# A change to a kernel

A Trainium2 kernel in Tile. Each change is traced through the code before it is run; then its result is given, and at the end why.

## The inputs

From the reference program:

~~~python
D_MODEL = 1024
BATCH = 1
SEQ = 512
DEPTH = 1
CHUNK = 64
Q_BLOCK = 128
EPS = 1e-6
DN_HEADS = 8
DN_DK = 128
DN_DV = 128
DN_CONV = 4
MLA_HEADS = 8
MLA_NOPE = 128
MLA_ROPE = 64
MLA_DV = 128
MLA_KV_RANK = 256
ROPE_THETA = 10000.0
D_FF = 2816
FFN_CONV = 3
DN_QK = DN_HEADS * DN_DK
DN_V = DN_HEADS * DN_DV
MLA_QD = MLA_HEADS * (MLA_NOPE + MLA_ROPE)
MLA_VD = MLA_HEADS * MLA_DV
IN_SPLITS = (DN_QK, DN_QK, DN_V, DN_V, DN_HEADS, DN_HEADS, MLA_QD, MLA_KV_RANK, MLA_ROPE, D_MODEL, D_MODEL)
D_IN = DN_QK * 2 + DN_V * 2 + DN_HEADS * 2 + MLA_QD + MLA_KV_RANK + MLA_ROPE + 2 * D_MODEL
PLE_DIM = 256
BRANCH_WIDTH = D_MODEL // 2
N_BRANCH = 4
SG_BLOCK = 128
SG_GROUPS = 4
SG_WIDTH = BRANCH_WIDTH
GLA_HEADS = 4
GLA_DK = 64
GLA_DV = BRANCH_WIDTH // GLA_HEADS
GLA_RANK = 16
GLA_TAU = 16.0
ATT_HEADS = 8
ATT_HD = BRANCH_WIDTH // ATT_HEADS
ATT_BAND = 9
MAX_REL = 256
REL_TABLE = CHUNK + MAX_REL
CONV_WIDTH = BRANCH_WIDTH
CONV_K = 31
D_FF_2 = 4 * D_MODEL
def setup_inputs(seed=0):
    out = dict(first_inputs(seed))
    for name, value in second_inputs(seed + 1).items():
        if name != "x":
            out[name + "_2"] = value
    return out
def setup_inputs(seed=0):
    import zlib
    import numpy as np
    out = dict(_drawn_inputs(seed))
    spreads = {}
    factors = {'norm1_w': 8.0,
     'dn_norm_w': 8.0,
     'mla_kv_norm_w': 8.0,
     'mla_w_uk': 3.143,
     'mla_q_norm_w': 8.0,
     'mla_k_norm_w': 8.0,
     'norm2_w': 7.398,
     'ffn_conv_b': 26.603,
     'sg_ln_g_2': 35.832,
     'sg_ln_b_2': 64.0,
     'gla_b_a_2': 16.563,
     'gla_norm_g_2': 31.984,
     'conv_dw_b_2': 70.896,
     'conv_ln_g_2': 200.0,
     'conv_ln_b_2': 200.0,
     'b_gate_2': 51.735,
     'norm3_g_2': 200.0,
     'b_ple_gate_2': 200.0,
     'norm1_g_2': 5.079,
     'sg_b_2': 25.296,
     'gla_w_a2_2': 4.927,
     'att_rel_bias_2': 31.533,
     'norm2_g_2': 8.0,
     'p_2': 8.0,
     'w_ple_gate_2': 8.0,
     'w_ple_2': 8.0}
    for name, (base, spread) in spreads.items():
        noise = np.random.default_rng([zlib.crc32(name.encode()), seed]).standard_normal(out[name].shape)
        drawn = base * np.exp(spread * noise) if base else spread * noise
        out[name] = __import__('jax').numpy.asarray(drawn.astype(out[name].dtype))
    for name, factor in factors.items():
        out[name] = (out[name] * factor).astype(out[name].dtype)
    return out
~~~

## The kernel

This version passes the check below. Parts that the changes do not touch are left out, as marked.

~~~python
from contextlib import ExitStack
import numpy as np
import concourse.bass as bass
import concourse.tile as tile
from concourse import mybir
F32 = mybir.dt.float32
F32R = mybir.dt.float32r
I32 = mybir.dt.int32
AF = mybir.ActivationFunctionType
ALU = mybir.AluOpType
AX = mybir.AxisListType
P = 128
T = 512
D = 1024
KD = 8
EPS = 1e-6
# ... lines 17 to 24 left out
VO = {}
# ... lines 26 to 48 left out
DNAMES = {_n for _n, _ in DCONSTS}
# ... lines 50 to 52 left out
def constants():
# ... lines 54 to 71 left out
    for h in range(2):
        for kind in range(2):
            for p in range(4):
                sel[64 + kind * 8 + 2 * p + h, h * 8 + kind * 4 + p] = 1.0
# ... lines 76 to 91 left out
def layout(i):
# ... lines 93 to 121 left out
    a["vecs"] = np.ascontiguousarray(np.concatenate([parts[n] for n, _ in VECS], axis=1))
# ... lines 123 to 129 left out
    a["w_dn"] = wtiles(w[:, :4096])
# ... lines 131 to 168 left out
def merge(*lists):
    items = []
    for pri, l in enumerate(lists):
        lo, hi, l = l if isinstance(l, tuple) else (0.0, 0.9 if pri == 0 else 1.0, l)
        for i, f in enumerate(l):
            items.append((lo + (hi - lo) * (i + 0.5) / len(l), pri, i, f))
    items.sort(key=lambda t: t[:3])
    for it in items:
        it[3]()
# ... lines 178 to 180 left out
def _body(ctx, tc, A):
    nc = tc.nc
    PS = bass.MemoryType.PSUM
    def pool(name, bufs=1, space=None, side="left"):
        if space is None:
            return tc.tile_pool(name=name, bufs=bufs, side=side, reuse_waits="tile")
        return tc.tile_pool(name=name, bufs=bufs, space=space, reuse_waits="tile")
# ... lines 188 to 201 left out
    def V(name, i=0, n=1):
        o, _ = VO[name]
# ... lines 204 to 206 left out
    before, group = [], []
# ... lines 208 to 212 left out
    def actf(func, **kw):
        if func not in (AF.Ln, AF.Exp):
            i = nc.scalar.activation(func=func, **kw)
            after(i, group)
            before.append(i)
            table[0] = None
            return i
        if table[0] is None:
            table[0] = tc.keep_in_program_order(nc.scalar.preload_act_table_set("natural_log_exp_and_others"))
            after(table[0], before)
            before.clear()
            group.clear()
        i = nc.scalar.activation(func=func, **kw)
        after(i, [table[0]])
        group.append(i)
        return i
    def acts(func, **kw):
        i = nc.scalar.activation(func=func, **kw)
        before.append(i)
        table[0] = None
        return i
    def rsqrt(pl, src, n, scale, bias):
# ... lines 235 to 237 left out
        nc.vector.tensor_scalar(out=a, in0=src, scalar1=scale, scalar2=bias, op0=ALU.mult, op1=ALU.add)
# ... lines 239 to 241 left out
        for _ in range(3):
# ... lines 243 to 246 left out
    def split_by(src, s, hi, lo):
        nc.scalar.activation(out=hi, in_=src, func=AF.Copy, scale=s)
        nc.vector.scalar_tensor_tensor(out=lo, in0=src, scalar=s, in1=hi.bitcast(F32), op0=ALU.mult, op1=ALU.subtract)
    def split(src, hi, lo):
        nc.scalar.activation(out=hi, in_=src, func=AF.Copy)
        nc.vector.tensor_tensor(out=lo, in0=src, in1=hi.bitcast(F32), op=ALU.subtract)
    def wload(src, kt, n):
        sp = SP[0]
        raw = sp.tile([P, CH], F32, tag="raw", name="raw", bufs=2)
        hi = sp.tile([P, CH], F32R, tag="hi", name="hi")
        lo = sp.tile([P, CH], F32R, tag="lo", name="lo")
        m = kt * n
        nc.sync.dma_start(out=raw[:, :m].rearrange("p (k c) -> p k c", k=kt), in_=src)
        split(raw[:, :m], hi[:, :m], lo[:, :m])
        return (hi[:, :m].rearrange("p (k c) -> p k c", k=kt), lo[:, :m].rearrange("p (k c) -> p k c", k=kt))
    def mm3(ps, wh, wl, xh, xl, start, stop):
        nc.tensor.matmul(ps, wh, xh, start=start, stop=False)
        nc.tensor.matmul(ps, wh, xl, start=False, stop=False)
        nc.tensor.matmul(ps, wl, xh, start=False, stop=stop)
    PSM = [None]
    def proj(w, xs, kt=KD, m=P, k0=0, ps=None, start=True, stop=True):
        xh, xl = xs
        wh, wl = w if isinstance(w, tuple) else wload(w, kt, m)
        if ps is None:
            ps = PSM[0].tile([P, T], F32, tag="mm", name="mm")
        o = ps if m == P else ps[:m]
        for k in range(kt):
            mm3(o, wh[:, k], wl[:, k], xh[:, k0 + k], xl[:, k0 + k],
                start and k == 0, stop and k == kt - 1)
        return ps
    def ada_steps(pl):
# ... lines 278 to 280 left out
        def one(j):
            if j % 4 == 0:
                st["am"] = pl.tile([P, 4, 2], F32, tag="am", name="am", bufs=2)
            for jj in (j, j + 1):
                for q in range(2):
                    raw = pl.tile([P, T], F32, tag="adraw", name="adraw", bufs=2)
                    qs = slice(q * T, q * T + T)
                    nc.sync.dma_start(out=raw, in_=A["w_adaT"][8 + jj][:, qs])
                    nc.vector.tensor_tensor_reduce(out=raw, in0=raw, in1=cb[:, qs], scale=1.0, scalar=0.0,
                                                   op0=ALU.mult, op1=ALU.add, accum_out=st["am"][:, jj % 4, q:q + 1])
            if j % 4 == 2:
                o = mod[:, 14 + j:18 + j]
                nc.vector.tensor_tensor(out=o, in0=st["am"][:, :, 0], in1=st["am"][:, :, 1], op=ALU.add)
                nc.vector.tensor_tensor(out=o, in0=o, in1=V("b_ada", 14 + j, 4), op=ALU.add)
        st = {}
        return [lambda j=j: one(j) for j in range(0, 32, 2)]
    def rms_rstd(pl, pst, src, kt, n, eps_ap):
        ps = pst.tile([P, T], F32, tag="st", name="stps")
        acc = None
        for k in range(kt):
            sq = pl.tile([P, T], F32, tag="sq", name="sq", bufs=2)
            nc.scalar.activation(out=sq, in_=src(k), func=AF.Square)
# ... lines 303 to 318 left out
    PSM[0] = psx.enter_context(pool("psm", 2, PS))
    hp_ = actx.enter_context(pool("hp"))
    H2t = hp_.tile([P, 2, KD, T], F32R, name="H")
    H = (H2t[:, 0], H2t[:, 1])
# ... lines 323 to 325 left out
    PRE = {}
    with pool("st0", 4, PS) as pst, pool("w0", 1) as w0:
# ... lines 328 to 338 left out
        def rows(j, m):
            raw = w0.tile([P, 2, D], F32, tag="ad", name="ad2", bufs=6)
# ... lines 341 to 345 left out
        def cols_(c0, m):
            ps = pst.tile([P, T], F32, tag="st", name="adrow")
            for q in range(2):
                raw = w0.tile([P, 4, T], F32, tag="ad", name="ad4", bufs=6)
# ... lines 350 to 355 left out
            pc = pst.tile([P, T], F32, tag="st", name="adcol")
            for i in range(4):
                nc.tensor.matmul(pc[:, i:i + 1], row[:, i * P:i * P + P], C("ones")[0:1, 0:1], start=True, stop=True)
            nc.vector.tensor_tensor(out=mod[:, m:m + 4], in0=pc[:, 0:4], in1=V("b_ada", m, 4), op=ALU.add)
        def modulate(k0, k1):
            nc.vector.scalar_tensor_tensor(out=s1[:, k0:k1], in0=mod[:, 8 + k0:8 + k1], scalar=1.0,
                                           in1=V("norm1_w", k0, k1 - k0), op0=ALU.add, op1=ALU.mult)
            for k in range(k0, k1):
                nc.scalar.activation(out=X0[:, k], in_=X0[:, k], func=AF.Identity, scale=s1[:, k:k + 1],
                                     bias=mod[:, k:k + 1])
                split(X0[:, k], H[0][:, k], H[1][:, k])
        ss = pst.tile([P, T], F32, tag="st", name="ssx")
        for k in range(KD):
            sq = w0.tile([P, T], F32, tag="sq", name="sq", bufs=3)
            nc.scalar.activation(out=sq, in_=X0[:, k], func=AF.Square)
            nc.tensor.matmul(ss, C("ones"), sq, start=(k == 0), stop=(k == KD - 1))
        rstd = w0.tile([P, T], F32, name="rstd")
        actf(AF.Ln, out=rstd, in_=ss, scale=1.0 / D, bias=eps)
        actf(AF.Exp, out=rstd, in_=rstd, scale=-0.5)
        for k in range(KD):
            nc.vector.tensor_tensor(out=X0[:, k], in0=X0[:, k], in1=rstd, op=ALU.mult)
        cols_(T, 8)
        rows(0, 0)
        rows(2, 2)
        modulate(0, 4)
        cols_(0, 4)
        PRE[8] = wload(A["w_dn"][8], KD, P)
        PRE["misc"] = wload(A["w_misc"], KD, 80)
        for j in range(4, KD, 2):
            rows(j, 8 + j)
            modulate(j, j + 2)
    OA = oap.tile([P, KD, T], F32, tag="oab", name="OA")
    dctx = ExitStack()
    dA = dctx.enter_context(pool("dA"))
# ... lines 390 to 398 stand in the diff
    def small(name):
        return dB.tile([P, 8, 4], F32, name=name)
    beta, G, gc, egc, kds = small("beta"), small("G"), small("gc"), small("egc"), small("kds")
    eglA, eglB = small("eglA"), small("eglB")
    al, t1, t2 = small("al"), small("t1"), small("t2")
    ea = dB.tile([P, 4], F32, name="ea")
    bc4 = [P, 8, 4]
    mab = dA.tile([80, T], F32, tag="cacc", name="mab", bufs=2)
    def misc():
        mps = proj(PRE.pop("misc"), H, m=80)
        nc.scalar.activation(out=krraw, in_=mps[0:64], func=AF.Copy)
        nc.scalar.activation(out=mab[64:80], in_=mps[64:80], func=AF.Copy)
    def ab():
        aps = ppre.tile([P, T], F32, tag="pre", name="aps")
        selap = C("sel")
        for c in range(8):
            for h in range(2):
# ... lines 416 to 430 left out
    def decay():
        gps = ppre.tile([P, T], F32, tag="pre", name="gps")
        Gf = G.rearrange("p c e -> p (c e)")
        for n, lh in enumerate(("trit", "bdones", "onesA", "onesB")):
            nc.tensor.matmul(gps[:, n * 32:n * 32 + 32], C(lh), Gf, start=True, stop=True)
        def gv(n):
            return gps[:, n * 32:n * 32 + 32].rearrange("p (c e) -> p c e", e=4)
        nc.vector.tensor_copy(out=gc, in_=gv(0))
        actf(AF.Exp, out=egc, in_=gc)
        nc.vector.tensor_tensor(out=t1, in0=gv(1), in1=gc, op=ALU.subtract)
        actf(AF.Exp, out=kds, in_=t1)
        actf(AF.Exp, out=eglA, in_=gv(2))
        actf(AF.Exp, out=eglB, in_=gv(3))
    tri_b = C("tri").unsqueeze(1).to_broadcast([P, 8, 64])
    trin_b = C("trin").unsqueeze(1).to_broadcast([P, 8, 64])
    ATT = [dB.tile([P, 4, P], F32, name=f"att{n}") for n in range(4)]
    for t in ATT:
        nc.gpsimd.memset(t, 0.0)
    Cl16 = dA.tile([P, 4, P], F32, name="Cl16")
    Cl32 = dA.tile([P, 4, P], F32, name="Cl32")
    nc.gpsimd.memset(Cl16, 0.0)
# ... lines 452 to 459 stand in the diff
            nc.vector.scalar_tensor_tensor(out=acc[:, s:], in0=ps[:, :T - s], scalar=V("dn_conv", widx * 4 + 3 - s),
                                           in1=acc[:, s:], op0=ALU.mult, op1=ALU.add)
# ... lines 462 to 487 stand in the diff
            ssp = pst.tile([P, T], F32, tag="st", name="ssp")
            for s in range(4):
                kind, h = divmod(s, 2)
                sq = dA.tile([P, 8, 64], F32, tag="dsq", name="dsq", bufs=2)
                nc.scalar.activation(out=sq, in_=st["KQ"][:, :, s], func=AF.Square)
                for c in range(8):
                    nc.tensor.matmul(ssp[64 * h:64 * h + 64, kind * 8 + c:kind * 8 + c + 1], sq[:, c],
                                     C("ones", 0, 1), start=True, stop=True)
            a, r = rsqrt(dB, ssp[:, 0:16], 16, 1.0, EPS)
            rq = dB.tile([P, 8], F32, tag="rq", name="rq", bufs=2)
            egq = dB.tile([P, 8], F32, tag="egq", name="egq", bufs=2)
            rki = dB.tile([P, 8], F32, tag="rki", name="rki")
            bp = dB.tile([P, 8], F32, tag="bp", name="bp")
            kdp = dB.tile([P, 8], F32, tag="kdp", name="kdp")
            nc.vector.tensor_tensor(out=bp, in0=r[:, 0:8], in1=r[:, 0:8], op=ALU.mult)
            nc.vector.tensor_tensor(out=bp, in0=bp, in1=beta[:, :, p], op=ALU.mult)
            nc.vector.tensor_tensor(out=st["E"], in0=st["E"], in1=bp.unsqueeze(2).to_broadcast(bc), op=ALU.mult)
# ... lines 505 to 509 left out
        def estep():
            GT = dA.tile([P, 8, 64], F32, tag="dsq", name="GT", bufs=2)
            nc.vector.tensor_tensor(out=GT, in0=tri_b, in1=G[:, :, p].unsqueeze(2).to_broadcast(bc), op=ALU.mult)
            gb = pst.tile([P, T], F32, tag="st", name="gb")
            nc.tensor.matmul(gb, C("bdones"), GT.rearrange("p c t -> p (c t)"), start=True, stop=True)
            E = dA.tile([P, 8, 64], F32, tag="E", name="E")
# ... lines 516 to 521 left out
            st["kd"], st["ut"], st["wt"], st["U"], st["X"], st["kp"], st["vt"] = [], [], [], [], [], [], []
        def kkstep(b):
            KQ, E, Cc = st["KQ"], st["E"], st["C"]
            kk = ppre.tile([P, 4, P], F32, tag="pre", name="kk")
            for c4 in range(4):
                c = 4 * b + c4
                for h in range(2):
                    nc.tensor.matmul(kk[64 * h:64 * h + 64, c4].rearrange("p (a t) -> p a t", a=2),
                                     KQ[:, c, h], KQ[:, c, h::2], start=True, stop=True)
            cs = slice(4 * b, 4 * b + 4)
            at = ATT[(2 * p + b) % 4]
            nc.vector.tensor_tensor(out=Cc[:, cs], in0=kk[:, :, 0:64], in1=E[:, cs], op=ALU.mult)
            for h in range(2):
                r0 = 64 * h
                nc.vector.tensor_tensor(out=at[r0:r0 + 64, :, r0:r0 + 64], in0=kk[r0:r0 + 64, :, 64:128],
                                        in1=E[r0:r0 + 64, cs], op=ALU.mult)
            scr = A["scr"][p]
            for h in range(2):
                for q4 in range(4):
                    r0 = h * 64 + q4 * 16
                    q0 = (h * 4 + q4) * 8 + 4 * b
                    nc.sync.dma_start(out=scr[0, q0:q0 + 4].rearrange("c j i -> j c i"),
                                      in_=Cc[r0:r0 + 16, cs, q4 * 16:q4 * 16 + 16])
        def tk(b):
            tp = ppre.tile([P, 4, P], F32, tag="pre", name="tpk")
            for c4 in range(4):
                nc.tensor.transpose(tp[:, c4], st["KQ"][:, 4 * b + c4, 0:2].rearrange("p h t -> p (h t)"), C("ident"))
            kp = dA.tile([P, 4, P], F32, tag="kp", name="kp", bufs=2)
            kd = dB.tile([P, 4, P], F32, tag="kd", name="kd", bufs=3)
            nc.vector.tensor_tensor(out=kp, in0=tp, in1=egc[:, 4 * b:4 * b + 4, p].unsqueeze(2).to_broadcast([P, 4, P]),
                                    op=ALU.mult)
            for c4 in range(4):
                nc.scalar.activation(out=kd[:, c4], in_=tp[:, c4], func=AF.Copy, scale=st["kdp"][:, 4 * b + c4:4 * b + c4 + 1])
            st["kp"].append(kp)
            st["kd"].append(kd)
        def tv(b):
            tp = ppre.tile([P, 4, P], F32, tag="pre", name="tpv")
            for c4 in range(4):
                nc.tensor.transpose(tp[:, c4], st["vf"][:, 4 * b + c4].rearrange("p h t -> p (h t)"), C("ident"))
            vt = dA.tile([P, 4, P], F32, tag="vt", name="vt", bufs=2)
            nc.vector.tensor_tensor(out=vt, in0=tp, in1=st["rki"][:, 4 * b:4 * b + 4].unsqueeze(2).to_broadcast([P, 4, P]),
                                    op=ALU.mult)
            st["vt"].append(vt)
        def load_bk():
# ... lines 566 to 569 left out
        def subst(ks):
            BK, UK = st["BK"], st["UK"]
            for k in ks:
                w = 16 - k
                TK = dA.tile([64, 256], F32, tag="TK", name="TK")
                tk = TK[:, :k * w].rearrange("p (a b) -> p a b", a=k)
                nc.vector.tensor_tensor(out=tk, in0=BK[:, 0:k, k:k + 1].to_broadcast([64, k, w]),
                                        in1=UK[:, k:k + 1, k:16].to_broadcast([64, k, w]), op=ALU.mult)
                nc.vector.tensor_tensor(out=UK[:, 0:k, k:16], in0=UK[:, 0:k, k:16], in1=tk, op=ALU.subtract)
        def wback():
# ... lines 580 to 585 left out
            for b in range(2):
# ... lines 587 to 598 left out
                st["U"].append(U)
                st["X"].append(Xb)
        def bdmm(lh, rh):
            pp = ppre.tile([P, 4, P], F32, tag="pre", name="pp")
            for c4 in range(4):
                nc.tensor.matmul(pp[:, c4], lh[:, c4], rh[:, c4], start=True, stop=True)
            return pp
        def lvl_steps(b):
            cs = slice(4 * b, 4 * b + 4)
            t = {}
            def s0():
                Cc = st["C"]
                for g in range(4):
                    r0 = 32 * g
                    i0 = (r0 % 64) + 16
                    nc.scalar.activation(out=Cl16[r0:r0 + 16, :, r0 + 16:r0 + 32], in_=Cc[r0:r0 + 16, cs, i0:i0 + 16],
                                         func=AF.Copy)
                for h in range(2):
                    r0 = 64 * h
                    nc.scalar.activation(out=Cl32[r0:r0 + 32, :, r0 + 32:r0 + 64], in_=Cc[r0:r0 + 32, cs, 32:64],
                                         func=AF.Copy)
                t["P"] = dA.tile([P, 4, P], F32, tag="Pb", name="Pb")
                pp = bdmm(Cl16, st["X"][b])
                nc.scalar.activation(out=t["P"], in_=pp, func=AF.Copy)
            def s1():
                Xb = st["X"][b]
                pp = bdmm(st["U"][b], t["P"])
                nc.vector.tensor_tensor(out=Xb, in0=Xb, in1=pp, op=ALU.subtract)
            def s2():
                U = st["U"][b]
                pp = bdmm(t["P"], U)
                nc.vector.tensor_tensor(out=U, in0=U, in1=pp, op=ALU.subtract)
            def s3():
                t["P"] = dA.tile([P, 4, P], F32, tag="Pb", name="Pb2")
                pp = bdmm(Cl32, st["X"][b])
                nc.scalar.activation(out=t["P"], in_=pp, func=AF.Copy)
            def s5():
                pp = bdmm(st["U"][b], st["vt"][b])
                ut = dB.tile([P, 4, P], F32, tag="ut", name="ut", bufs=3)
                nc.scalar.activation(out=ut, in_=pp, func=AF.Copy)
                st["ut"].append(ut)
            def s6():
                pp = bdmm(st["kp"][b], st["U"][b])
                wt = dB.tile([P, 4, P], F32, tag="wt", name="wt", bufs=3)
                nc.scalar.activation(out=wt, in_=pp, func=AF.Copy)
                st["wt"].append(wt)
# ... lines 645 to 655 stand in the diff
            b, c4 = divmod(c, 4)
            if c == 0:
                st["o"] = dB.tile([P, 8, P], F32, tag="o", name="o")
                st["ss"] = dB.tile([P, 8], F32, tag="os", name="os", bufs=2)
                st["vn"] = st["ut"][0][:, 0]
                return
            S = st["S"]
            pw = pch.tile([P, P], F32, tag="c1", name="pw")
            for h in range(2):
                nc.tensor.matmul(pw[64 * h:64 * h + 64], st["wt"][b][:, c4, 64 * h:64 * h + 64], S[:, h],
                                 start=True, stop=True)
            vn = dB.tile([P, P], F32, tag="vn", name="vn", bufs=2)
            nc.vector.tensor_tensor(out=vn, in0=st["ut"][b][:, c4], in1=pw, op=ALU.subtract)
            st["vn"] = vn
            pc = pch.tile([P, 2, P], F32, tag="c2", name="pc")
            for h in range(2):
                nc.tensor.matmul(pc[64 * h:64 * h + 64, 1], st["KQ"][:, c, 2 + h], S[:, h], start=True, stop=True)
            st["pc"] = pc
        def update(c):
            b, c4 = divmod(c, 4)
# ... lines 676 to 691 stand in the diff
            nc.scalar.activation(out=o[:, c], in_=pc[:, 0], func=AF.Copy, scale=st["rq"][:, c:c + 1])
            if c > 0:
                nc.vector.scalar_tensor_tensor(out=o[:, c], in0=pc[:, 1], scalar=st["egq"][:, c:c + 1], in1=o[:, c],
                                               op0=ALU.mult, op1=ALU.add)
            junk = dB.tile([P, P], F32, tag="junk", name="junk")
            nc.scalar.activation(out=junk, in_=o[:, c], func=AF.Square, accum_out=st["ss"][:, c:c + 1])
        def post():
# ... lines 699 to 706 stand in the diff
                    sl = slice(256 * b, 256 * b + 256)
                    nc.vector.scalar_tensor_tensor(
# ... lines 709 to 728 stand in the diff
        g0 = [misc, ab, decay] if t == 0 else []
        if 1 <= t <= 4:
            pr, l0, l1 = pre_steps(t - 1)
        pj = proj_steps(t) if t < 4 else gate_steps("w_gdn", range(4 * (t - 4), 4 * (t - 4) + 4), GT4, g_alloc)
        if t >= 2:
# ... lines 734 to 741 stand in the diff
    PI = 3.1415925
    yg = rctx.enter_context(pool("yg2", 1, side="right"))
    mctx = ExitStack()
    def ya_step(m):
        yp = proj(A["w_out_dn"][m], (OAs[:, 0], OAs[:, 1]))
        g = GT4[m // 4][:, m % 4]
        nc.vector.scalar_tensor_tensor(out=g, in0=g, scalar=1.0, in1=yp, op0=ALU.add, op1=ALU.mult)
    mpx = ExitStack()
    pst = mpx.enter_context(pool("mst", 1, PS))
    psc = mpx.enter_context(pool("psc", 2, PS))
    ptp = mpx.enter_context(pool("ptp", 1, PS))
    pov = mpx.enter_context(pool("pov", 1, PS))
    m1 = mctx.enter_context(pool("m1"))
    ckh = m1.tile([P, 2, T], F32R, name="ckh")
    ckl = m1.tile([P, 2, T], F32R, name="ckl")
    cosT = m1.tile([P, T], F32, name="cosT")
    sinT = m1.tile([P, T], F32, name="sinT")
# ... lines 759 to 761 left out
    def rope(raw, wn, wsn, dst, pl):
# ... lines 763 to 766 left out
        nc.vector.scalar_tensor_tensor(out=dst, in0=raw, scalar=V(wn), in1=cosT, op0=ALU.mult, op1=ALU.mult)
        nc.vector.scalar_tensor_tensor(out=sw, in0=sw, scalar=V(wsn), in1=sinT, op0=ALU.mult, op1=ALU.mult)
        nc.vector.tensor_tensor(out=dst, in0=dst, in1=sw, op=ALU.add)
    with pool("m0") as m0:
# ... lines 771 to 787 left out
        for m in range(2):
            ps = proj(A["w_ckv"][m], H)
# ... lines 790 to 807 left out
    VT2 = kqp.tile([P, 2, 4, 2, P], F32, tag="KQ", name="VT2")
    MS = [dict() for _ in range(4)]
    def BLOCKS(sc, tr, pv):
        return [(sc, 0), (sc, 1), (tr, 0), (pv, 0), (tr, 1), (sc, 2), (pv, 1), (tr, 2), (sc, 3), (pv, 2), (tr, 3), (pv, 3)]
    def stageA(h):
        hp, hh = divmod(h, 2)
        st = MS[hp]
        rr = slice(64 * hh, 64 * hh + 64)
        def vstep():
            wh, wl = wload(A["w_uv"][hp], 2, 256)
            VT = VT2[:, hp % 2]
            for th in range(2):
                ps = PSM[0].tile([P, 2, 256], F32, tag="mm", name="vps")
# ... lines 821 to 829 left out
        def qrstep():
            qrr = m2.tile([P, T], F32, tag="qrr", name="qrr", bufs=1)
            ps = proj(A["w_qr"][hp], H)
# ... lines 833 to 846 left out
        def qstep():
            qps = proj(A["w_qn"][h], H)
            sq = squares(qps)
            nc.vector.tensor_tensor(out=sq[rr], in0=sq[rr], in1=st["qsq"][rr], op=ALU.add)
            s_ = pst.tile([P, T], F32, tag="st", name="mst")
# ... lines 852 to 860 left out
        def kstep():
            kps = proj(A["w_uk"][h], (ckh, ckl), kt=2)
            sq = squares(kps)
            nc.vector.tensor_tensor(out=sq[0:64], in0=sq[0:64], in1=ksq[0:64], op=ALU.add)
            s_ = pst.tile([P, T], F32, tag="st", name="mst")
# ... lines 866 to 874 left out
    def stageB(h):
        hp, hh = divmod(h, 2)
        st = MS[hp]
        rr = slice(64 * hh, 64 * hh + 64)
        def scores(qb):
# ... lines 880 to 884 left out
            mm3(sc[:, :W], qh[:, qs], ql[:, qs], kh[:, :W], kl[:, :W], True, False)
# ... lines 886 to 899 left out
        def trans(qb):
            N = P * (qb + 1)
            pm = st["pm", qb]
            tp = ptp.tile([P, T], F32, tag="tp", name="tp")
            for kb in range(qb + 1):
                nc.tensor.transpose(tp[:, kb * P:kb * P + P], pm[:, kb * P:kb * P + P], C("ident"))
            pT = m2.tile([P, T], F32, tag="pT", name="pT")
            nc.scalar.activation(out=pT[:, :N], in_=tp[:, :N], func=AF.Copy)
# ... lines 908 to 921 left out
    def gml(m):
        gp = proj(A["w_gml"][m], H)
        sgs[m] = yg.tile([P, T], F32, tag="sg", name="sg", bufs=3)
        acts(func=AF.Tanh, out=sgs[m], in_=gp, scale=0.5)
    for t in range(9):
# ... lines 927 to 931 left out
        merge(sb, sa, yf)
    mpx.close()
    mctx.close()
    with pool("mx") as mx_:
# ... lines 936 to 939 left out
        def yb(m):
            yp = proj(A["w_out_mla"][m], (OBs[:, 0], OBs[:, 1]))
# ... lines 942 to 966 left out
            ps = pst.tile([P, T], F32, tag="st", name="nps")
# ... lines 968 to 972 left out
        def xsplit(dst, k, g):
            nc.scalar.activation(out=dst[:, 0, k], in_=X[:, k], func=AF.Copy, scale=g)
            nc.vector.scalar_tensor_tensor(out=dst[:, 1, k], in0=X[:, k], scalar=g, in1=dst[:, 0, k].bitcast(F32),
# ... lines 976 to 983 left out
        for m in range(8):
            ps = proj(A["w_o"][m], (MXs[:, 0], MXs[:, 1]))
# ... lines 986 to 989 left out
    psm = PSM[0]
# ... lines 991 to 995 left out
    with pool("f2", 2) as f2, pool("fst", 1, PS) as pst:
        H2 = hx.tile([P, 2, KD, T], F32R, tag="H", name="H2")
# ... lines 998 to 1001 left out
        for q in range(2):
            wh, wl = wload(A["w_ple"][4 * q:4 * q + 4].rearrange("m p k c -> p m k c"), 8, P)
            for m4 in range(4):
                ps = psm.tile([P, T], F32, tag="mm", name="plps")
                for k in range(2):
                    mm3(ps, wh[:, 2 * m4 + k], wl[:, 2 * m4 + k], PTs[:, 0, k], PTs[:, 1, k], k == 0, k == 1)
# ... lines 1008 to 1018 left out
        with pool("f1") as f1:
            FF = f1.tile([P, 2, 22, T], F32R, name="FF")
            for f in range(22):
                pa = proj(A["ffn_up"][f], (H2h, H2l))
# ... lines 1023 to 1028 left out
                pv = proj(A["ffn_up"][22 + f], (H2h, H2l))
                nc.vector.tensor_tensor(out=fa, in0=pv, in1=fa, op=ALU.mult)
                split(fa, FF[:, 0, f], FF[:, 1, f])
            XU = hx.tile([P, 2, KD, T], F32R, tag="H", name="XU")
            acc = norm_new()
            for m in range(8):
                ps = None
                for k0, k1 in ((0, 8), (8, 15), (15, 22)):
                    ps = proj(A["ffn_down"][m][:, k0:k1], (FF[:, 0], FF[:, 1]), kt=k1 - k0, k0=k0, ps=ps,
# ... lines 1038 to 1046 left out
    XN_ = (XN[:, 0], XN[:, 1])
    XU_ = (XU[:, 0], XU[:, 1])
    MG = x1p.tile([P, KD, T], F32, name="MG")
    sgp = bctx.enter_context(pool("sgp", 2))
    def tok_steps(w, dst_fn):
        ws = {}
        def one(hf, tb):
            if tb == 0:
                ws[hf] = [wload(w[hf][:, 4 * q:4 * q + 4], 4, 256) for q in range(2)]
            ps = psm.tile([P, T], F32, tag="mm", name="tps")
            ts = slice(tb * P, tb * P + P)
            o_ = ps[:, :256]
            for k in range(KD):
                wh, wl = ws[hf][k // 4]
                xh, xl = XN[:, 0, k, ts], XN[:, 1, k, ts]
                nc.tensor.matmul(o_, xh, wh[:, k % 4], start=(k == 0), stop=False)
                nc.tensor.matmul(o_, xh, wl[:, k % 4], start=False, stop=False)
                nc.tensor.matmul(o_, xl, wh[:, k % 4], start=False, stop=(k == KD - 1))
            dst_fn(tb, slice(hf * 256, hf * 256 + 256), o_)
        return [lambda hf=hf, tb=tb: one(hf, tb) for hf in range(2) for tb in range(4)]
    def branch_steps(n, Y, last=None):
        def one(m):
            gp = proj(A["w_ga4"][n, m], XN_)
            sg = sgp.tile([P, T], F32, tag="sg", name="bsg")
            acts(AF.Tanh, out=sg, in_=gp, scale=0.5, bias=hs[:, n * 8 + m:n * 8 + m + 1])
            yp = proj(A["w_br"][n, m], Y(), kt=4)
            if n == 0:
                nc.vector.scalar_tensor_tensor(out=MG[:, m], in0=sg, scalar=1.0, in1=yp, op0=ALU.add, op1=ALU.mult)
            else:
                nc.vector.scalar_tensor_tensor(out=sg, in0=sg, scalar=1.0, in1=yp, op0=ALU.add, op1=ALU.mult)
                nc.vector.tensor_tensor(out=MG[:, m], in0=MG[:, m], in1=sg, op=ALU.add)
            if last is not None:
                last(m)
        return [lambda m=m: one(m) for m in range(8)]
# ... lines 1081 to 1089 left out
    pst = cpx.enter_context(pool("cst", 1, PS))
# ... lines 1091 to 1094 left out
    def conf_proj(m):
        raw = m < 2
        src = XU_ if raw else XN_
        gp = proj(A["w_cg"][m], src)
        sg = sgp.tile([P, T], F32, tag="sg", name="csg")
        if raw:
            nc.vector.tensor_tensor(out=sg, in0=gp, in1=rstd1, op=ALU.mult)
            acts(AF.Tanh, out=sg, in_=sg, scale=0.5)
        else:
            acts(AF.Tanh, out=sg, in_=gp, scale=0.5)
        ap_ = proj(A["w_ca"][m], src)
# ... lines 1106 to 1116 left out
    def conv(m, r):
        for s in r:
# ... lines 1119 to 1121 left out
            if s == r[0]:
                tc.keep_in_program_order(i)
    def xn_steps():
        def one(k):
            h = ca.tile([P, T], F32, tag="nh", name="nh", bufs=2)
            nc.vector.scalar_tensor_tensor(out=h, in0=X[:, k], scalar=V("n1g", k), in1=rstd1, op0=ALU.mult, op1=ALU.mult)
            split(h, XN[:, 0, k], XN[:, 1, k])
        return [lambda k=k: one(k) for k in range(KD)]
# ... lines 1130 to 1137 left out
    def yad(i):
        if YAD[0] is None:
            YAD[0] = hx.tile([P, 2, 2, 4, T], F32R, tag="H", name="YAD")
# ... lines 1141 to 1143 left out
    dpx = ExitStack()
    dst = dpx.enter_context(pool("dst", 1, PS))
# ... lines 1146 to 1156 left out
    def su(m):
        ps = proj(A["w_su"][m], XN_)
        acts(AF.Gelu_apprx_tanh, out=u[:, m], in_=ps)
    mvs = sa.tile([P, 4, 2], F32, name="mvs")
    def sln():
# ... lines 1162 to 1165 left out
        _, r = rsqrt(sa, mvs[:, :, 1], 4, 1.0, EPS)
# ... lines 1167 to 1171 left out
    def smix(g):
        Y = yad(0)
        ps = dst.tile([P, T], F32, tag="st", name="mxp")
# ... lines 1175 to 1185 left out
    merge(dense, conv_list[:13])
    dpx.close()
# ... lines 1188 to 1199 left out
    def g_a():
        ps = proj(A["w_ga"], XN_, m=16)
        nc.scalar.activation(out=gar, in_=ps[0:16], func=AF.Copy)
    def g_k(m):
        ps = proj(A["w_gk"][m], XN_)
        nc.scalar.activation(out=kg[:, m], in_=ps, func=AF.Copy)
    def g_q(m):
        ps = proj(A["w_gq"][m], XN_)
# ... lines 1208 to 1211 left out
        ps = pst.tile([P, T], F32, tag="st", name="cps")
# ... lines 1213 to 1235 left out
    merge(glap + br0[0:4], conv_list[13:])
# ... lines 1237 to 1241 left out
    gst = gpx.enter_context(pool("gst", 2, PS))
# ... lines 1243 to 1246 left out
    def g_pre(m):
        ps = gst.tile([P, T], F32, tag="st", name="zps")
# ... lines 1249 to 1268 left out
    def g_tr(m):
        za = gst_[m]["za"]
        kdt = gs.tile([P, 4, P], F32, tag="zb", name="kdt", bufs=2)
        tp = gst.tile([P, 4, P], F32, tag="st", name="tpg")
        for tb in range(4):
            nc.tensor.transpose(tp[:, tb], za[:, tb * P:tb * P + P], C("ident"))
        nc.scalar.activation(out=kdt, in_=tp, func=AF.Copy)
# ... lines 1276 to 1293 left out
        op_ = gst.tile([P, 4, P], F32, tag="st", name="ogp")
# ... lines 1295 to 1302 left out
    def g_norm():
        _, r = rsqrt(gs, ost.rearrange("p a h -> p (a h)"), 16, 1.0 / 128, EPS)
# ... lines 1305 to 1309 left out
    def g_r(h):
        rg = gs.tile([P, T], F32, tag="rg", name="rg", bufs=1)
        ps = proj(A["w_gr"][h], XN_)
# ... lines 1313 to 1315 left out
    def g_fin(h):
        YB = YBs[0]
        rg = gst_[0]["rg"]
        tp = gst.tile([P, 4, P], F32, tag="st", name="tpo2")
        for tb in range(4):
            nc.tensor.transpose(tp[:, tb], og[:, tb, h * P:h * P + P], C("ident"))
        t = gs.tile([P, T], F32, tag="za", name="got", bufs=2)
        nc.vector.scalar_tensor_tensor(out=t, in0=tp.rearrange("p a b -> p (a b)"), scalar=V("gng", h),
# ... lines 1324 to 1331 left out
    merge(scan[0], br0[4:8], cfin[:2])
    merge(scan[1], cfin[2:], avt)
# ... lines 1334 to 1337 left out
    merge([g_norm] + [f for h in range(4) for f in (lambda h=h: g_r(h), lambda h=h: g_fin(h))], br3[0:3])
# ... lines 1339 to 1346 left out
    bsc = bpx.enter_context(pool("bsc", 2, PS))
    btp = bpx.enter_context(pool("btp", 1, PS))
    bpo = bpx.enter_context(pool("bpo", 1, PS))
    YC = ycp.tile([P, 2, 4, T], F32R, name="YC")
    QK = {}
    def qk(hp, kind):
        ps = proj(A["w_aq" if kind == 0 else "w_ak"][hp], XN_)
        sc = 0.125 if kind == 0 else 1.0
        ts = [ba.tile([P, T], F32R, tag=f"qk{kind}{i}", name=f"qk{kind}{i}", bufs=2) for i in range(2)]
        if kind == 1:
            kls = [ba.tile([P, T], F32R, tag=f"kl{i}", name=f"kl{i}", bufs=2) for i in range(2)]
        for i, t in enumerate(ts):
            hi, ot = slice(64 * i, 64 * i + 64), slice(64 - 64 * i, 128 - 64 * i)
            nc.scalar.activation(out=t[hi], in_=ps[hi], func=AF.Copy, scale=sc)
            if kind == 1:
                nc.scalar.activation(out=t[ot], in_=ps[hi], func=AF.Copy)
                nc.gpsimd.memset(kls[i][ot].bitcast(F32), 0.0)
            nc.vector.scalar_tensor_tensor(out=t[ot] if kind == 0 else kls[i][hi], in0=ps[hi], scalar=sc,
                                           in1=t[hi].bitcast(F32), op0=ALU.mult, op1=ALU.subtract)
        QK[hp, kind] = ts if kind == 0 else ts + kls
    bst_ = {}
    def bhead(hp, hh):
        h = 2 * hp + hh
        rr = slice(64 * hh, 64 * hh + 64)
        st = {}
# ... lines 1372 to 1394 left out
        def trans(qb):
            N = P * (qb + 1)
            s_ = st["s", qb]
            tp = btp.tile([P, T], F32, tag="tp", name="btp")
            for kb in range(qb + 1):
                nc.tensor.transpose(tp[:, kb * P:kb * P + P], s_[:, kb * P:kb * P + P], C("ident"))
            pT = ba.tile([P, T], F32, tag="pT", name="bpT", bufs=2)
            nc.scalar.activation(out=pT[:, :N], in_=tp[:, :N], func=AF.Copy)
# ... lines 1403 to 1421 left out
    merge(band, br3[3:] + branch_steps(1, lambda: (YB[:, 0], YB[:, 1])))
# ... lines 1423 to 1431 left out
    HN = hx.tile([P, 2, KD, T], F32R, tag="H", name="HN")
    acc = norm_new()
    for m in range(8):
        ps = proj(A["w_out2"][m], (MS[:, 0], MS[:, 1]))
# ... lines 1436 to 1441 left out
    with pool("lp", 1) as lp, pool("lp2", 2) as lp2, pool("hst", 2, PS) as pst:
# ... lines 1443 to 1445 left out
        with pool("hp3", 1) as hp3:
            for half in range(2):
                F2 = hp3.tile([P, 2, 16, T], F32R, tag="F2", name="F2")
                for f in range(16):
                    ps = proj(A["w_ff1"][16 * half + f], (HN[:, 0], HN[:, 1]))
# ... lines 1451 to 1454 left out
                if half == 1:
                    HG = hx.tile([P, 2, KD, T], F32R, tag="H", name="HG")
                    acc = norm_new()
                for m in range(8):
                    ps = None
                    for q in range(2):
                        k0 = 16 * half + 8 * q
                        ps = proj(A["w_ff2"][m][:, k0:k0 + 8], (F2[:, 0], F2[:, 1]), k0=8 * q, ps=ps,
# ... lines 1463 to 1472 left out
        def gate(m, gp, sl):
            w = sl.stop - sl.start
            sg = lp2.tile([P, T], F32, tag="sg", name="psg")[:, :w]
            nc.vector.tensor_tensor(out=sg, in0=gp, in1=r3[:, sl], op=ALU.mult)
# ... lines 1477 to 1485 left out
            ps = pst.tile([P, T], F32, tag="st", name="nps")[:, :w]
# ... lines 1487 to 1489 left out
        def final_out(sl, ks):
            w = sl.stop - sl.start
            t = lp2.tile([P, FO, w], F32, tag="fo", name="fo", bufs=4)
            for i, k in enumerate(ks):
                nc.vector.scalar_tensor_tensor(out=t[:, i], in0=X[:, k, sl], scalar=V("fg", k), in1=rstd[:, sl],
                                               op0=ALU.mult, op1=ALU.mult)
            nc.sync.dma_start(out=A["out"][:, ks.start:ks.stop, sl], in_=t[:, :len(ks)])
        FO = 2
        halves = [slice(0, T // 2), slice(T // 2, T)]
        for m in range(7):
            ple(m, gate(m, proj(A["w_pg"][m], (HG[:, 0], HG[:, 1])), slice(0, T)), slice(0, T))
        wh, wl = wload(A["w_pg"][7], KD, P)
        gps = []
        for sl in halves:
            gp = psm.tile([P, T], F32, tag="mm", name="gph")[:, :T // 2]
            for k in range(KD):
                mm3(gp, wh[:, k], wl[:, k], HG[:, 0, k, sl], HG[:, 1, k, sl], k == 0, k == KD - 1)
            gps.append(gp)
# ... lines 1508 to 1516 left out
def kernel(**inputs):
# ... lines 1518 to 1520 left out
    arrays, A = {}, {}
    for name, a in layout({k: np.asarray(v) for k, v in inputs.items()}).items():
        arrays[f"in_{name}"] = a
        A[name] = nc.dram_tensor(f"in_{name}", a.shape, mybir.dt.from_np(a.dtype), kind="ExternalInput").ap()
    A["scr"] = nc.dram_tensor("scr", (4, 3, 64, 16, 16), F32, kind="Internal").ap()
    A["toep"] = nc.dram_tensor("toep", (8, P, T), F32, kind="Internal").ap()
    A["ple"] = nc.dram_tensor("ple", (P, KD, T), F32, kind="Internal").ap()
    A["out"] = nc.dram_tensor("out_0_dram", (P, KD, T), F32, kind="ExternalOutput").ap()
# ... lines 1529 to 1533 left out
~~~

## The check

Each version is built for the chip and then run in the instruction-level simulator with its race detector on. The run must end, and the outputs must be finite and agree with the reference within bounds. A version can fail by a data race, a semaphore race, a deadlock, NaN or inf, wrong values, a read of memory that it has not written, or a refusal by the build. The simulator fills memory that was never written with NaN and refuses most reads of bytes that still belong to an earlier tile. Tile gives a tile its slot at its first write; tiles of one tag take their slots in the order in which the code first writes them, while other ready work may be reordered; a deadlock over slots is found when the kernel is built. The race detector takes semaphore waits and drains, with what follows from them, as order. Queue order serves between TensorE's matmuls and transposes, except in the row-tile case below; on another engine it does not order a compute instruction's write after an earlier compute instruction's read, whatever the distance. It also counts as data races, when nothing orders them, two engines on one PSUM bank and 32-partition quadrant, reads included; two matmuls from different row tiles of one tiling mode into one bank and quadrant; and two Pool instructions in which different Q7 cores both read or both write the same 16 partitions, the cores being counted from each operand's start partition. A wait on an engine's compute instruction covers its earlier compute instructions. Most reads of SBUF or PSUM bytes last written under another tensor's name are refused, padding included.

## Change 1, to the kernel above

~~~diff
--- before.py
+++ after.py
@@ -390,9 +390,9 @@
     dB = dctx.enter_context(pool("dB"))
     dpx = ExitStack()
     pst = dpx.enter_context(pool("pst", 1, PS))
-    ppre = dpx.enter_context(pool("ppre", 1, PS))
+    ppre = dpx.enter_context(pool("ppre", 2, PS))
     pch = dpx.enter_context(pool("pch", 1, PS))
-    psS = dpx.enter_context(pool("psS", 2, PS))
+    psS = dpx.enter_context(pool("psS", 1, PS))
     DCt = dA.tile([P, NDCST], F32, name="DC")
     DC[0] = DCt
     nc.sync.dma_start(out=DCt, in_=A["dconsts"])
@@ -452,8 +452,17 @@
     nc.gpsimd.memset(Cl32, 0.0)
     ST = [dict() for _ in range(4)]
     bc = [P, 8, 64]
-    def conv_silu(widx, dst):
-        ps = proj(PRE.pop(widx, A["w_dn"][widx]), H)
+    def k_steps(src, done):
+        st = {}
+        def one(k):
+            if k == 0:
+                st["w"] = src if isinstance(src, tuple) else wload(src, KD, P)
+                st["ps"] = PSM[0].tile([P, T], F32, tag="mm", name="mm")
+            mm3(st["ps"], st["w"][0][:, k], st["w"][1][:, k], H[0][:, k], H[1][:, k], k == 0, k == KD - 1)
+            if k == KD - 1:
+                done(st["ps"])
+        return [lambda k=k: one(k) for k in range(KD)]
+    def conv_silu(widx, dst, ps):
         acc = dA.tile([P, T], F32, tag="cacc", name="cacc", bufs=2)
         nc.scalar.activation(out=acc, in_=ps, func=AF.Copy, scale=V("dn_conv", widx * 4 + 3))
         for s in range(1, 4):
@@ -462,26 +471,29 @@
         acts(func=AF.Silu, out=dst, in_=acc.rearrange("p (c t) -> p c t", t=64))
     def proj_steps(p):
         st = ST[p]
-        def one(kind, h):
+        def one(kind, h, ps):
             if "KQ" not in st:
                 st["KQ"] = kqp.tile([P, 8, 4, 64], F32, tag="KQ", name="KQ")
             if kind == 2 and "vf" not in st:
                 st["vf"] = dA.tile([P, 8, 2, 64], F32, tag="vf", name="vf", bufs=2)
             if kind == 0:
-                conv_silu(8 + 2 * p + h, st["KQ"][:, :, h])
+                conv_silu(8 + 2 * p + h, st["KQ"][:, :, h], ps)
             elif kind == 1:
-                conv_silu(2 * p + h, st["KQ"][:, :, 2 + h])
+                conv_silu(2 * p + h, st["KQ"][:, :, 2 + h], ps)
             else:
-                conv_silu(16 + 2 * p + h, st["vf"][:, :, h])
-        return [lambda kind=kind, h=h: one(kind, h) for kind in range(3) for h in range(2)]
+                conv_silu(16 + 2 * p + h, st["vf"][:, :, h], ps)
+        def tile_steps(kind, h):
+            w = (8, 0, 16)[kind] + 2 * p + h
+            done = lambda ps: one(kind, h, ps)
+            return k_steps(PRE.pop(w, A["w_dn"][w]), done)
+        return [tile_steps(kind, h) for kind in range(3) for h in range(2)]
     def z_steps(p):
         st = ST[p]
-        def one(h):
+        def one(h, zps):
             zs = dB.tile([P, T], F32, tag=f"zs{h}", name=f"zs{h}")
-            zps = proj(A["w_dn"][24 + 2 * p + h], H)
             acts(func=AF.Silu, out=zs, in_=zps)
             st[f"zs{h}"] = zs
-        return [lambda h=h: one(h) for h in range(2)]
+        return [k_steps(A["w_dn"][24 + 2 * p + h], lambda ps, h=h: one(h, ps)) for h in range(2)]
     def pre_steps(p):
         st = ST[p]
         def sums():
@@ -645,11 +657,39 @@
             return [s0, s1, s2, s3, s2, s5, s6]
         def gap():
             pass
-        early = ([estep, sums] + [lambda b=b: kkstep(b) for b in range(2)] + [load_bk]
-                 + [lambda f=f, b=b: f(b) for b in range(2) for f in (tk, tv)]
-                 + [lambda ks=ks: subst(ks) for ks in (range(15, 11, -1), range(11, 8, -1), range(8, 4, -1), range(4, 0, -1))]
-                 + [wback])
-        return early, lvl_steps(0), lvl_steps(1)
+        sub = [lambda ks=ks: subst(ks) for ks in (range(15, 11, -1), range(11, 8, -1), range(8, 4, -1), range(4, 0, -1))]
+        early = [(0, estep), (1, sums), (2, lambda: kkstep(0)), (3, lambda: kkstep(1)), (3, load_bk),
+                 (5, lambda: tk(0)), (5, lambda: tv(0)), (6, lambda: tk(1)), (6, lambda: tv(1)),
+                 (4, sub[0]), (5, sub[1]), (6, sub[2]), (7, sub[3]), (8, wback)]
+        def lvl(b, i0):
+            return [(i0 + d, f) for d, f in zip((0, 1, 1, 2, 3, 4, 4), lvl_steps(b))]
+        return early, lvl(0, 10), lvl(1, 0)
+    def in_slots(pj, *lists):
+        steps = [f for l in pj for f in l]
+        n = len(steps)
+        slots = [[] for _ in range(16)]
+        for l in lists:
+            for i, f in l:
+                slots[i].append(f)
+        at = 0
+        for i, s in enumerate(slots):
+            for f in s:
+                f()
+            end = (i + 1) * n // 16
+            for f in steps[at:end]:
+                f()
+            at = end
+    pinned = []
+    def pin(on):
+        if on:
+            for n in ("matmul", "transpose"):
+                f = getattr(nc.tensor, n)
+                pinned.append((n, f))
+                setattr(nc.tensor, n, lambda *a, f=f, **k: tc.keep_in_program_order(f(*a, **k)))
+        else:
+            for n, f in pinned:
+                setattr(nc.tensor, n, f)
+            pinned.clear()
     def chain_steps(p):
         st = ST[p]
         def state(c):
@@ -676,16 +716,17 @@
             o, vn, S = st["o"], st["vn"], st.get("S")
             if c < 7:
                 Sn = dB.tile([P, 2, P], F32, tag="S", name="S", bufs=2)
+                ss = psS.tile([P, 2, P], F32, tag="S", name="ss")
                 for h in range(2):
-                    ss = psS.tile([P, P], F32, tag="S", name="ss")
-                    nc.tensor.matmul(ss, st["kd"][b][64 * h:64 * h + 64, c4], vn[64 * h:64 * h + 64],
+                    nc.tensor.matmul(ss[:, h], st["kd"][b][64 * h:64 * h + 64, c4], vn[64 * h:64 * h + 64],
                                      start=True, stop=True)
-                    if c == 0:
-                        nc.vector.tensor_copy(out=Sn[:, h], in_=ss)
-                    else:
+                if c == 0:
+                    nc.vector.tensor_copy(out=Sn, in_=ss)
+                else:
+                    for h in range(2):
                         egl = (eglA, eglB)[h]
                         nc.vector.scalar_tensor_tensor(out=Sn[:, h], in0=S[:, h], scalar=egl[:, c, p:p + 1],
-                                                       in1=ss, op0=ALU.mult, op1=ALU.add)
+                                                       in1=ss[:, h], op0=ALU.mult, op1=ALU.add)
                 st["S"] = Sn
             pc = st["pc"] if c else pch.tile([P, 2, P], F32, tag="c2", name="pc")
             nc.tensor.matmul(pc[:, 0], ATT[(2 * p + b) % 4][:, c4], vn, start=True, stop=True)
@@ -699,8 +740,10 @@
             o, os = st["o"], st["ss"]
             _, r = rsqrt(dB, os, 8, 1.0 / 128, EPS)
             nc.vector.tensor_tensor(out=o, in0=o, in1=r.unsqueeze(2).to_broadcast([P, 8, P]), op=ALU.mult)
+        def turn():
+            o = st["o"]
             for b in range(2):
-                tp = pch.tile([P, 4, P], F32, tag="c2", name="tpo")
+                tp = ppre.tile([P, 4, P], F32, tag="pre", name="tpo")
                 for c4 in range(4):
                     nc.tensor.transpose(tp[:, c4], o[:, 4 * b + c4], C("ident"))
                 for h in range(2):
@@ -709,20 +752,22 @@
                         out=OA[:, 2 * p + h, sl].rearrange("p (c t) -> p c t", t=64), in0=tp[:, :, 64 * h:64 * h + 64],
                         scalar=V("dn_nw"), in1=st[f"zs{h}"][:, sl].rearrange("p (c t) -> p c t", t=64),
                         op0=ALU.mult, op1=ALU.mult)
-        return [lambda f=f, c=c: f(c) for c in range(8) for f in (state, update)] + [post]
+        def begin():
+            state(0)
+            update(0)
+        return [begin] + [lambda f=f, c=c: f(c) for c in range(1, 8) for f in (state, update)] + [post, turn]
     GT4 = []
     def gate_steps(wg, ms, tiles, alloc):
-        def one(m):
+        def one(m, gp):
             if m % 4 == 0:
                 tiles.append(alloc())
-            gp = proj(A[wg][m], H)
             acts(func=AF.Tanh, out=tiles[m // 4][:, m % 4], in_=gp, scale=0.5)
-        return [lambda m=m: one(m) for m in ms]
+        return [k_steps(A[wg][m], lambda ps, m=m: one(m, ps)) for m in ms]
     def g_alloc():
         return kqp.tile([P, 4, T], F32, tag="KQ", name="GT4")
     adas = ada_steps(dA)
     NADA = (0, 2, 2, 2, 4, 6)
-    late = []
+    late, turns = [], []
     for t in range(6):
         ch = chain_steps(t - 2) if t >= 2 else []
         pr = l0 = l1 = []
@@ -734,8 +779,17 @@
             pj[2:2] = z_steps(t - 2)
         na = NADA[t]
         ad, adas = adas[:na], adas[na:]
-        merge((0, 0.9, ch), (0, 0.68, pr), (0.7, 1, l0), (0.04, 0.27, late), pj, (0, 0.5, ad), (0, 0.6, g0))
+        if t == 0:
+            merge([lambda l=l: [f() for f in l] for l in pj], (0, 0.6, g0))
+        else:
+            if t == 1:
+                pin(True)
+            in_slots(pj, turns, [(min(i, 14), f) for i, f in enumerate(ch[:-1])], late, pr, l0,
+                     [(1 + i, f) for i, f in enumerate(ad)])
+            turns = [(0, ch[-1])] if ch else []
         late = l1
+    pin(False)
+    turns[0][1]()
     dpx.close()
     dctx.close()
     OB = oap.tile([P, KD, T], F32, tag="oab", name="OB")
~~~

### Trace

1. Hunks in order.
- Pools: `ppre` 1→2 bufs, `psS` 2→1 (PSUM banks).
- `k_steps`: splits `proj` into 8 steps, tag "mm"; `conv_silu` now takes `ps`.
- `proj_steps`, `z_steps`: lists of k-steps; `PRE.pop` moves to list-building time.
- `pre_steps`: steps carry slot numbers; new `in_slots`; new `pin` wraps matmul and transpose in `keep_in_program_order`.
- `update`: `ss` becomes one `[P, 2, P]` tile of tag "S", both h matmuls write it.
- `post` split, new `turn`; `tpo` moves from `pch` "c2" to `ppre` "pre"; `begin` joins state(0) and update(0).
- `gate_steps`: k-steps.
- Main loop: `merge` for t=0 only, `in_slots` for t≥1, `turn` deferred by one t.

2. PSUM banks. psm 2, pst 1, ppre 2, pch 2 (tags "c1", "c2"), psS 1: 8 banks. Before it was 2+1+1+2+2 = 8, so the total is the same. `ss` is 2×128×4 = 1024 B per partition, inside one 2 KiB bank. It fits.

3. `update`, trip t=2, p=0, c=0 (b=0, c4=0), run by `begin` in slot 0:
`nc.tensor.matmul(ss[:, h], st["kd"][b][64 * h:64 * h + 64, c4], vn[64 * h:64 * h + 64], start=True, stop=True)`.
- h=0: operands on SBUF partitions 0–63, K=64, M=128, N=128. Output is partitions 0–127, bytes 0–511 of the bank.
- h=1: operands on partitions 64–127, same shape. Output is partitions 0–127, bytes 512–1023 of the same bank.

The Trainium skill, "TensorE: Matmul & The Clock Gate", states that the row of the tile position comes from the partition where the operands start. So h=0 is row tile 0 and h=1 is row tile 64, both of one tiling mode (64×128). Both write all four quadrants.

4. Does anything order the two writes? In the old code `ss = psS.tile([P, P], ...)` stood inside the h loop with 2 bufs, so each row tile had its own tile and bank. The change removes that separation.
- The evacuation `tensor_copy(out=Sn, in_=ss)` now follows both matmuls, so no wait through VectorE falls between them.
- They write disjoint columns of one tile on one engine. Tile gives two TensorE instructions queue order only, and the check says queue order does not serve across row tiles.
- `pin(True)` has been on since t=1. It holds issue order, which is neither a semaphore wait nor a drain, and it keeps the two matmuls adjacent.
- h=1 waits on `kd` and `vn`. At c=0 these are ScalarE copies made before h=0 could start, so they carry no order after h=0.

The Trainium skill, "PSUM — Partial Sum Buffer", states that different row tiles cannot access one bank at the same time, and that two such writes into one bank and quadrant raise a collision. The check lists this case as a data race. It recurs for c=0..6 and p=0..3, 28 pairs, on every schedule.

5. Values in `ss`: the second `start=True` clears bits and leaves data, and nothing accumulates afterwards. Both halves are written before `Sn` reads them. At c=7 no `ss` is made. The arithmetic is unchanged.

6. Does an earlier row-tile pair exist? In `state`, `pw` and `pc` use full-K operands with outputs at 64h, which are column tiles on different quadrants. `kkstep` and `sums` have the same form. The other operands are full-K. None is a row-tile pair.

7. `k_steps`. At k=0 it loads weights and opens "mm", at k=7 it calls `done`. Groups in `steps` run one after another, so one "mm" group is open at a time with 2 bufs. Interleaved matmuls go to other banks. `PRE.pop(8)` happens at t=0 (kind 0, p=0, h=0) and yields a tuple, which `isinstance` handles. `in_slots` ends at `16 * n // 16 = n`, so all steps run. The largest slot index is 10+4 = 14, below 16.

8. Slot order, data side.
- `ch[:-1]` has 1+14+1 = 16 entries. Index 14 is update(7) and index 15 is `post`, both in slot 14, in that order.
- state(c) is at slot 2c−1 and update(c) at 2c. state(4) at slot 7 needs `wt[1]` and `ut[1]`. `late` (`lvl(1, 0)`) ends at slot 4, which is in time.
- `l0` starts at slot 10, after `wback` at 8, tk(0) and tv(0) at 5. It ends at 14, before `begin` of the next t.
- `sub[0]` at slot 4 follows `load_bk` at 3.

All Python lookups resolve.

9. Can single-slot tags deadlock under the pin?
- `o` (1 buf): `turn` of p runs in slot 0 before `begin` of p+1, because `turns` is the first list.
- `zs{h}` (1 buf): with z steps n=64, 4 steps per slot, and `zs0` is written at step 23 in slot 5, after `turn` in slot 0. z(p) is written at t=p+2 and read at t=p+3.
- "kd" (3 bufs): tk(0) of p+1 at slot 5 takes the third slot. tk(1) at slot 6 needs `kd[0]` of p released. Its last reader is update(3), slot 6, and the chain list comes before `pr`. This closes.
- "ut"/"wt" (3 bufs): b=0 of p+1 at slot 14 finds b=0 of p released after slot 6. b=1 of p+1 at slot 4 of the next t finds b=1 of p released at slot 14.
- "kp"/"vt" (2 bufs): b=1 of p is last read at slot 4 in `late`, and b=0 earlier. New writes come at slots 5 and 6.
- ATT: kkstep of p+1 writes `ATT[(2p+2+b)%4]` while the chain reads `(2p+b)%4`, which are disjoint.
- "Pb": each tile's readers precede the next write.
- `Cc` is read by `late` s0 in slot 0, before kkstep at slot 2.

No cycle appears in the printed lines.

10. `pin` replaces `nc.tensor.matmul` by `setattr`. The Trainium skill does not say whether the builder allows it. `tpo` is `[P, 4, P]` fp32, 2048 B, one "pre" bank, read by VectorE, which is legal. The last `turn` runs before `dpx.close()`. No SBUF tile is added.

11. Weighing. Banks, shapes and the visible slot rotation close, so the build is expected to go through. The remaining risks are a refusal or a slot deadlock from lines left out. The fault shown by the printed code is the pair of steps 3–4: row tiles 0 and 64 writing one bank and the same quadrants with only queue order between them, first at t=2, c=0, on every schedule. The forecast is a data race by PSUM bank conflict.

Verdict before the run: it fails with a data race (chance of passing: 6 in 100).

### Result

The version failed with a data race.

~~~text
PsumBankConflict: PSUM bank conflict (core 0): PE WRITE(ss_1124) and the earlier PE WRITE(ss_1124) both use PSUM bank 7, partitions 0-31, and nothing orders them: the earlier instruction is PE instruction #458 and engine PE is only synchronized with PE instructions through #435. PSUM collision: two Tensor Engine matmuls from different row tiles (stationary operands at SBUF partitions 0 and 64, tiling mode 64x128) write the same PSUM bank quadrant (partitions 0-127 and 0-127) without ordering. The PE array runs different row tiles of one tiling mode concurrently; on trn2 this is NRT error 1004 (PSUM_COLLISION) at 4 or more fp32 columns per matmul and silently wrong sums at 1-2 columns.
Prior Instruction I-1125 :  PE Matmult wait:S[Activation_49]>=107 out=[dt.float32@ss_1124_set:[[256, 128], [1, 128]]] in=[dt.float32@ut_1088_set:[[512, 64], [1, 128]], dt.float32@kd_802_set:[[512, 64], [1, 128]]] start_tensor_calc=True stop_tensor_calc=True tile_size=(64, 128) tile_position=(0, 0) 
Current Instruction I-1126 :  PE Matmult out=[dt.float32@ss_1124_set+128:[[256, 128], [1, 128]]] in=[dt.float32@ut_1088_set+32768:[[512, 64], [1, 128]], dt.float32@kd_802_set+32768:[[512, 64], [1, 128]]] start_tensor_calc=True stop_tensor_calc=True tile_size=(64, 128) tile_position=(64, 0)  update:S[PE_49]+=2
~~~

## Trying a fix

Steps 3 and 4 found this. `ss_1124` is the `[P, 2, P]` tile: I-1125 writes `ss[:, 0]` at tile position (0, 0), and I-1126 writes `ss[:, 1]` at (64, 0), both in bank 7. Each row tile needs its own bank, within eight.

~~~diff
--- before.py
+++ after.py
@@ -717,15 +717,16 @@
             if c < 7:
                 Sn = dB.tile([P, 2, P], F32, tag="S", name="S", bufs=2)
-                ss = psS.tile([P, 2, P], F32, tag="S", name="ss")
+                ss = [psS.tile([P, P], F32, tag="S", name="ss"), pch.tile([P, P], F32, tag="c1", name="ss1")]
                 for h in range(2):
-                    nc.tensor.matmul(ss[:, h], st["kd"][b][64 * h:64 * h + 64, c4], vn[64 * h:64 * h + 64],
+                    nc.tensor.matmul(ss[h], st["kd"][b][64 * h:64 * h + 64, c4], vn[64 * h:64 * h + 64],
                                      start=True, stop=True)
                 if c == 0:
-                    nc.vector.tensor_copy(out=Sn, in_=ss)
+                    for h in range(2):
+                        nc.vector.tensor_copy(out=Sn[:, h], in_=ss[h])
                 else:
                     for h in range(2):
                         egl = (eglA, eglB)[h]
                         nc.vector.scalar_tensor_tensor(out=Sn[:, h], in0=S[:, h], scalar=egl[:, c, p:p + 1],
-                                                       in1=ss[:, h], op0=ALU.mult, op1=ALU.add)
+                                                       in1=ss[h], op0=ALU.mult, op1=ALU.add)
                 st["S"] = Sn
             pc = st["pc"] if c else pch.tile([P, 2, P], F32, tag="c2", name="pc")
~~~

Row tile 0 now writes the "S" bank and row tile 64 the "c1" bank, so the pair never shares one. The total stays eight banks. The "c1" slot rotates cleanly: `pw` is read into `vn` before the h=1 product needs it, and the next `pw` needs the finished `Sn` anyway. No wait cycle arises under the pin. The remaining risk is a later fault that the early stop at t=2 hid. Chance of passing: 87 in 100.

The patched version passed the check.

The run confirms that with the `S` and `c1` banks the pair no longer conflicts, that the eight banks suffice and that no hidden fault fails the check; it was not run on a chip. The patch cures the fault. For c=1..6 the `c1` wait adds no new order: the h=1 product needs `vn`, whose subtraction has already read `pw`. At c=0 there is no `pw`, and `vn` is a slice of `ut`; the slot then waits only for the read of `pw` in state(7) of the previous p, where there is one. It gives up the single `tensor_copy(out=Sn, in_=ss)` at c=0. The printed code shows no other such pair to mend.

## Why change 1 failed

The rule comes from the Trainium skill, "PSUM — Partial Sum Buffer": matmuls from different row tiles of one tiling mode must not write one bank and quadrant without synchronisation, even in disjoint columns. The base kernel had the same two matmuls, protected by one `ss` tile per h in a pool of 2 bufs. A chip would be harmed: that page gives error 1004 at 4 or more fp32 columns, and these matmuls write 128 (not run).

The trace in hindsight. Steps 3 and 4 decided it, and they hold.

- Step 6, "The other operands are full-K", is false: the `cols_` matmul with `C("ones")[0:1, 0:1]` contracts over one partition. The claim also covered `ab`, whose matmul lines are left out.
- Step 9, "with z steps n=64", holds for t=2 and 3 only. At t=4 and 5 n=48, and step 23 falls in slot 7.
- Step 9, "b=1 of p released at slot 14", is false: the last reader of `ut` and `wt` is state(7), slot 13. "b=0 of p released after slot 6" is one slot late: the last reader is state(3), slot 5.

Steps 9 and 10 left buffer counts and `setattr` open. The failing version was built and ran as far as the conflict, which settles refusal and slot deadlock for it; the patched version passed with both unchanged. The count of 28 pairs is not shown by a run, since one pair is reported.

To carry over. When a change merges PSUM tiles to save a bank, check the operand start partitions of every matmul that now writes the shared tile. Different row tiles of one tiling mode on the same quadrants need separate banks, a wait or an explicit drain, since disjoint columns and issue order do not separate them.
